# A change to a kernel

A Trainium2 kernel in raw Bass for eight cores. Each change is traced through the code before it is run; then its result is given, and at the end why.

## The inputs

From the reference program:

~~~python
D_MODEL = 1024
BATCH = 4
SEQ = 4096
DEPTH = 1
DEC_BATCH = 32
DEC_SEQ = 8
PAST_LEN = 8192
PAGE_SIZE = 128
N_DA_HEADS = 4
DA_DK = 64
DA_DV = 128
DA_WIDTH = N_DA_HEADS * DA_DV
QK_WIDTH = N_DA_HEADS * 2 * DA_DK
N_SG_GROUPS = 4
SG_CH = (D_MODEL - DA_WIDTH) // N_SG_GROUPS
SG_WIDTH = N_SG_GROUPS * SG_CH
CHUNK = 128
IN_WIDTH = 2 * QK_WIDTH + DA_WIDTH + 2 * SG_WIDTH
MIX_WIDTH = DA_WIDTH + SG_WIDTH
N_BUCKETS = 32
MAX_DISTANCE = 128
Q_BLOCK = 128
N_EXPERT_GROUPS = 4
EXPERTS_PER_GROUP = 4
N_EXPERTS = N_EXPERT_GROUPS * EXPERTS_PER_GROUP
TOP_K_IN_GROUP = 2
D_EXPERT = 512
N_MOD = 6
EPS = 1e-6
def setup_inputs(seed: int = 0) -> dict:
    key = jax.random.key(seed)
    ks = jax.random.split(key, 32)
    n_pages = PAST_LEN // PAGE_SIZE
    n_pool = (DEC_BATCH * n_pages * 5) // 4
    f32 = jnp.float32
    def nrm(k, shape, s):
        return jax.random.normal(k, shape, f32) * s
    page_table = jax.random.permutation(ks[6], n_pool)[:DEC_BATCH * n_pages]
    page_table = page_table.reshape(DEC_BATCH, n_pages).astype(jnp.int32)
    return {
        'x_prompt': nrm(ks[0], (BATCH, SEQ, D_MODEL), 1.0),
        'x_sample': nrm(ks[1], (DEC_BATCH, DEC_SEQ, D_MODEL), 1.0),
        'c_prompt': nrm(ks[2], (BATCH, D_MODEL), 1.0),
        'c_sample': nrm(ks[3], (DEC_BATCH, D_MODEL), 1.0),
        'cache_k': nrm(ks[4], (n_pool, DEPTH, PAGE_SIZE, N_DA_HEADS, 2 * DA_DK), 1.0),
        'cache_v': nrm(ks[5], (n_pool, DEPTH, PAGE_SIZE, N_DA_HEADS, DA_DV), 1.0),
        'page_table': page_table,
        'w_ada': nrm(ks[7], (DEPTH, D_MODEL, N_MOD * D_MODEL), 0.5 * D_MODEL ** -0.5),
        'b_ada': nrm(ks[8], (DEPTH, N_MOD * D_MODEL), 0.01),
        'w_in': nrm(ks[9], (DEPTH, D_MODEL, IN_WIDTH), D_MODEL ** -0.5),
        'w_o': nrm(ks[10], (DEPTH, MIX_WIDTH, D_MODEL), MIX_WIDTH ** -0.5),
        'lam_q1': nrm(ks[11], (DEPTH, DA_DK), 0.1),
        'lam_k1': nrm(ks[12], (DEPTH, DA_DK), 0.1),
        'lam_q2': nrm(ks[13], (DEPTH, DA_DK), 0.1),
        'lam_k2': nrm(ks[14], (DEPTH, DA_DK), 0.1),
        'g_subln': 1.0 + nrm(ks[15], (DEPTH, DA_DV), 0.02),
        'rel_bias': nrm(ks[16], (N_BUCKETS, N_DA_HEADS), 0.5),
        'g_sg_ln': 1.0 + nrm(ks[17], (DEPTH, N_SG_GROUPS, SG_CH), 0.02),
        'b_sg_ln': nrm(ks[18], (DEPTH, N_SG_GROUPS, SG_CH), 0.02),
        'w_s': nrm(ks[19], (DEPTH, N_SG_GROUPS, CHUNK, CHUNK), CHUNK ** -0.5),
        'b_s': 1.0 + nrm(ks[20], (DEPTH, N_SG_GROUPS, CHUNK), 0.1),
        'w_rg': nrm(ks[21], (DEPTH, D_MODEL, N_EXPERT_GROUPS), D_MODEL ** -0.5),
        'b_rg': nrm(ks[22], (DEPTH, N_EXPERT_GROUPS), 0.01),
        'w_re': nrm(ks[23], (DEPTH, D_MODEL, N_EXPERTS), D_MODEL ** -0.5),
        'b_re': nrm(ks[24], (DEPTH, N_EXPERTS), 0.01),
        'w_gate': nrm(ks[25], (DEPTH, N_EXPERTS, D_MODEL, D_EXPERT), D_MODEL ** -0.5),
        'w_up': nrm(ks[26], (DEPTH, N_EXPERTS, D_MODEL, D_EXPERT), D_MODEL ** -0.5),
        'w_down': nrm(ks[27], (DEPTH, N_EXPERTS, D_EXPERT, D_MODEL), D_EXPERT ** -0.5),
        'g_final': 1.0 + nrm(ks[28], (D_MODEL,), 0.02),
    }
~~~

## The kernel

This version passes the check below. Parts that the changes do not touch are left out, as marked.

~~~python
import numpy as np
import concourse.bass as bass
import concourse.mybir as mybir
F32 = mybir.dt.float32
BF16 = mybir.dt.bfloat16
I32 = mybir.dt.int32
AF = mybir.ActivationFunctionType
ALU = mybir.AluOpType
AX = mybir.AxisListType
_ESZ = {}
def _esz(dt):
    s = str(dt)
# ... lines 13 to 22 left out
def box(ap):
# ... lines 24 to 27 left out
    off = ap.offset
# ... lines 29 to 31 left out
    if tn.startswith('PSum'):
        f0 = (off % dims[0][0]) * esz
        end = f0 + (sum((c - 1) * abs(s) for s, c in dims[1:]) + 1) * esz
# ... lines 35 to 59 left out
class Prog:
# ... lines 61 to 113 left out
    def mm(self, out, lhsT, rhs, start=True, stop=True, **kw):
        return self._add('pe', 'c', lambda e: e.matmul(out, lhsT, rhs, start=start, stop=stop, **kw),
                         [lhsT, rhs], [out])
    def tr(self, out, in_, ident):
        return self._add('pe', 'c', lambda e: e.transpose(out, in_, ident), [in_, ident], [out])
    def act(self, out, in_, func, bias=0.0, scale=1.0, accum_out=None):
        rd = [in_]
        if not isinstance(bias, (int, float)):
            rd.append(bias)
        if not isinstance(scale, (int, float)):
            rd.append(scale)
        kw = {}
        if accum_out is not None:
            kw['accum_out'] = accum_out
        return self._add('act', 'c', lambda e: e.activation(out, in_, func, bias=bias, scale=scale, **kw),
                         rd, [out, accum_out])
    def ts(self, eng, out, in0, s1, s2=None, op0=ALU.mult, op1=None, accum_out=None):
        rd = [in0]
        if not isinstance(s1, (int, float)):
            rd.append(s1)
        if s2 is not None and not isinstance(s2, (int, float)):
            rd.append(s2)
        kw = {}
        if op1 is not None:
            kw['op1'] = op1
        if accum_out is not None:
            kw['accum_out'] = accum_out
        return self._add(eng, 'c', lambda e: e.tensor_scalar(out, in0, s1, s2, op0, **kw), rd, [out, accum_out])
    def tt(self, eng, out, in0, in1, op):
        return self._add(eng, 'c', lambda e: e.tensor_tensor(out, in0, in1, op), [in0, in1], [out])
    def stt(self, eng, out, in0, scalar, in1, op0, op1):
        rd = [in0, in1]
        if not isinstance(scalar, (int, float)):
            rd.append(scalar)
        return self._add(eng, 'c', lambda e: e.scalar_tensor_tensor(out, in0, scalar, in1, op0, op1), rd, [out])
    def copy(self, eng, out, in_):
        if eng == 'act':
            return self._add('act', 'c', lambda e: e.copy(out, in_), [in_], [out])
        return self._add(eng, 'c', lambda e: e.tensor_copy(out, in_), [in_], [out])
    def red(self, eng, out, in_, op, axis=AX.X):
        return self._add(eng, 'c', lambda e: e.tensor_reduce(out, in_, axis, op), [in_], [out])
    def recip(self, out, in_):
        return self._add('dve', 'c', lambda e: e.reciprocal(out, in_), [in_], [out])
    def memset(self, eng, ap, val):
        return self._add(eng, 'c', lambda e: e.memset(ap, val), [], [ap])
    def dma(self, q, out, in_, extra_reads=(), **kw):
        kind = 'sw' if q == 'pool' else 'dma'
        return self._add(q, kind, lambda e: e.dma_start(out=out, in_=in_, **kw), [in_] + list(extra_reads), [out])
    def custom(self, eng, kind, fn, reads, writes):
        return self._add(eng, kind, fn, reads, writes)
    def emit(self):
# ... lines 165 to 202 left out
        for op in ops:
# ... lines 204 to 217 left out
            for key, val in need.items():
# ... lines 219 to 221 left out
                op.waits.append((key, val))
                nwaits += 1
        self.stats = dict(n_ops=len(ops), n_waits=nwaits, marked=dict(cnt), n_dma=dict(di))
        import contextlib
        with contextlib.ExitStack() as st:
            esem = {}
            for e in ['pe', 'act', 'dve', 'pool']:
                for k in range((cnt.get(e, 0) + EPOCH - 1) // EPOCH + 1):
                    esem[(e, k)] = st.enter_context(nc.semaphore('es_%s_%d' % (e, k)))
# ... lines 231 to 233 left out
            def run(e, eng):
# ... lines 235 to 243 left out
                if e == 'sp':
                    for s_, o in last_on_sem.items():
                        eng.wait_ge(dsem[s_], o.semval)
# ... lines 247 to 264 left out
D = 1024
EPS = 1e-6
LAM_INIT = 0.2
NCORES = 8
NEG = -30000.0
# ... lines 270 to 273 left out
def _pblk(t, pos):
    return (t // 2) * 4 + (t % 2) + 2 * pos
NT = 48
TPS = 12
def build_program(do_sample=True):
    nc = bass.Bass("TRN2", target_bir_lowering=False)
    def din(name, shape, dt=F32):
        return nc.dram_tensor(name, list(shape), dt, kind="ExternalInput").ap()
# ... lines 282 to 307 left out
    lstr_in = din("lstr", [128, 128], BF16)
    iotab_in = din("iotab", [128, 128], BF16)
    gfin_in = din("gfin", [1, D])
    ident_in = din("ident", [128, 128], BF16)
    identf_in = din("identf", [128, 128])
    sel_in = din("sel", [5, 160])
    if do_sample:
# ... lines 315 to 324 stand in the diff
    kp = dout("kp", [2048, 512])
    vp = dout("vp", [2048, 512])
    ks = dout("ks", [32, 512])
    vso = dout("vso", [32, 512])
    sgv = dout("sgv", [32, 512])
# ... lines 330 to 334 left out
    P = Prog(nc)
    with contextlib.ExitStack() as st:
      if True:
            def sb(name, shape, dt):
                return st.enter_context(nc.sbuf_tensor("s_" + name, list(shape), dt))
            A1 = sb("A1", [128, 52480], BF16)
            A2 = sb("A2", [128, 20480], BF16)
            idb = sb("idb", [128, 128], BF16)
            idf = sb("idf", [128, 128], F32)
            onesb = sb("onesb", [128, 128], BF16)
# ... lines 345 to 355 left out
            sml = sb("sml", [128, 64], F32)
            ssb = sb("ssb", [128, 64], F32)
            xt = [sb("xt%d" % i, [128, D], F32) for i in range(2)]
            sq = sb("sq", [128, D], BF16)
            cst = sb("cst", [128, 8], F32)
            xn = [sb("xn%d" % i, [128, D], BF16) for i in range(4)]
            W3 = sb("W3", [128, 13312], BF16)
            QT = A1[:, 0:8192].rearrange("p (h t) -> p h t", h=4)
            SGT = A1[:, 8192:16384].rearrange("p (g t) -> p g t", g=4)
# ... lines 365 to 371 stand in the diff
            SH2 = [A1[:, 16384 + i * 2048:16384 + (i + 1) * 2048].bitcast(F32) for i in range(4)]
            h2b = [A1[:, 24576 + i * 1024:24576 + (i + 1) * 1024] for i in range(2)]
            WST = [A1[:, i * 12288:(i + 1) * 12288] for i in range(4)]
            WIN = A2[:, 0:20480].rearrange("p (k n) -> p k n", k=8)
            WO = A2[:, 0:8192].rearrange("p (k n) -> p k n", k=8)
            RTALL = A2[:, 16384:16384 + 2048].bitcast(F32)
# ... lines 378 to 381 left out
            vst = W3[:, 5120:6144].bitcast(F32)
            k16 = W3[:, 6144:6656]
            uT = W3[:, 6656:7680].rearrange("p (g t) -> p g t", g=4)
            vln = W3[:, 7680:8704].bitcast(F32)
            vlb = W3[:, 8704:9216]
            sqv = W3[:, 9216:10240].bitcast(F32)
            gtmp = W3[:, 10240:11264].bitcast(F32)
# ... lines 389 to 396 stand in the diff
            x1b = W3[:, 2048:4096].bitcast(F32)
            xnf = W3[:, 4096:6144].bitcast(F32)
            tmpf = W3[:, 6144:8192].bitcast(F32)
            xg = [W3[:, i * 1024:(i + 1) * 1024] for i in range(3)]
            xT = [W3[:, 3072 + i * 1024:3072 + (i + 1) * 1024].rearrange("p (k t) -> p k t", k=8) for i in range(2)]
            hrow = [W3[:, 5120 + i * 512:5120 + (i + 1) * 512] for i in range(2)]
            hTt = [W3[:, 6144 + i * 512:6144 + (i + 1) * 512].rearrange("p (f t) -> p f t", f=4) for i in range(2)]
            silt = [W3[:, 7168 + i * 1024:7168 + (i + 1) * 1024].bitcast(F32) for i in range(2)]
            yst = [W3[:, 9216 + i * 2048:9216 + (i + 1) * 2048].bitcast(F32) for i in range(2)]
            pall = st.enter_context(nc.psum_tensor("pb", [128, 4096], F32))
            pb = [pall[:, i * 512:(i + 1) * 512] for i in range(8)]
            pbi = [0]
            nbanks = [8]
            def nextbank():
                b = pb[pbi[0] % nbanks[0]]
                pbi[0] += 1
                return b
# ... lines 414 to 427 left out
            def pcopy(eng, out, in_):
                if eng == 'act':
                    P.act(out, in_, AF.Copy)
                else:
                    P.copy(eng, out, in_)
# ... lines 433 to 453 left out
            neglam = sml[:, 5:6]
            P.ts('dve', sml[:, 9:10], sml[:, 8:9], 1.0 - LAM_INIT, None, op0=ALU.mult)
            gsubc = sml[:, 9:10]
# ... lines 457 to 466 left out
            scs = xt[1][0:5, :]
            P.act(scs, cint, AF.Silu)
            b0 = nextbank()
            for kc in range(8):
                P.tr(b0[:, kc * 5:(kc + 1) * 5], scs[:, kc * 128:(kc + 1) * 128], idf[0:5, 0:5])
            scT = sq[:, 0:40].rearrange("p (k r) -> p k r", k=8)
# ... lines 473 to 478 stand in the diff
                P.dma('pool', wa, w_ada[:, n * 256:(n + 1) * 256].rearrange("(k p) n -> p k n", p=128))
                P.dma('sp', bac[0:5, 0:256], b_ada[:, n * 256:(n + 1) * 256].to_broadcast([5, 256]))
                bk = nextbank()
                for kc in range(8):
                    P.mm(bk[0:5, 0:256], scT[:, kc, :], wa[:, kc, :], start=(kc == 0), stop=(kc == 7))
# ... lines 484 to 512 left out
            for i in range(5):
                for h in range(4):
                    col = (i * 4 + h) * 128
# ... lines 516 to 527 left out
            def ln_groups(ps, rows, out_f32, out_bf):
# ... lines 529 to 532 left out
                pv = ps.rearrange("p (g c) -> p g c", g=4)
# ... lines 534 to 547 left out
                P.copy('dve', out_bf, out_f32)
            nbanks[0] = 7
            bNorm = pb[7]
            def prepass(e):
# ... lines 552 to 557 stand in the diff
                for i in range(n // 128):
                    for h in range(4):
                        c = col + i * 4 + h
                        P.mm(bNorm[:, c:c + 1], v[:, h, i * 128:(i + 1) * 128], onesb[:, 0:1])
            for g in range(8):
# ... lines 563 to 577 left out
                for j in range(4):
                    pblk = g * 4 + j
# ... lines 580 to 601 left out
                for hh in range(2):
                    bk = nextbank()
                    for h2 in range(2):
                        h = hh * 2 + h2
                        for dk in range(8):
                            P.mm(bk[:, h2 * 256:(h2 + 1) * 256], WIN[:, dk, h * 128:(h + 1) * 128], hT[:, dk, 0:256],
                                 start=(dk == 0), stop=(dk == 7))
# ... lines 609 to 615 stand in the diff
                        gi = hh * 2 + h2
                        for dk in range(8):
                            P.mm(bk[:, h2 * 256:(h2 + 1) * 256], WIN[:, dk, 1536 + gi * 128:1536 + (gi + 1) * 128], hT[:, dk, 0:256],
                                 start=(dk == 0), stop=(dk == 7))
                    pcopy(evac_eng(), uT[:, hh * 2:hh * 2 + 2, :], bk[:].rearrange("p (h t) -> p h t", h=2))
# ... lines 621 to 644 left out
            SK = sb("SK", [128, 4, 32], BF16)
            SVs = [xn[1 + s_ // 2][0:8, (s_ % 2) * 512:(s_ % 2 + 1) * 512] for s_ in range(4)]
            SQ = sb("SQ", [128, 4, 32], BF16)
# ... lines 648 to 681 left out
            for dk in range(8):
                P.mm(bk[0:32, :], hT[:, dk, 0:32], WIN[:, dk, 2048:2560], start=(dk == 0), stop=(dk == 7))
            ln_groups(bk[0:32, :], 32, vln[0:32, :], vlb[0:32, :])
            P.dma('sp', sgv, vln[0:32, :])
            bk2 = nextbank()
            for gi in range(4):
# ... lines 688 to 695 stand in the diff
            bk = nextbank()
# ... lines 697 to 774 stand in the diff
                for half in range(2):
                    bk = nextbank()
                    for fc in range(8):
                        P.mm(bk[0:rows, :], mT_chunks[fc], WO[:, fc, half * 512:(half + 1) * 512], start=(fc == 0), stop=(fc == 7))
# ... lines 779 to 805 left out
            lstr = A1[:, 32768:32896]
            iotab = A1[:, 32896:33024]
            P.dma('sp', rc, rconst_in)
            P.dma('sp', lstr, lstr_in)
            P.dma('sp', iotab, iotab_in)
            for t in range(16):
# ... lines 812 to 965 stand in the diff
            gfinA = xn[0][:].bitcast(F32)
            gfinB = xn[1][:].bitcast(F32)
            P.dma('sp', gfinA, gfin_in[:, 0:512].to_broadcast([128, 512]))
            P.dma('sp', gfinB, gfin_in[:, 512:1024].to_broadcast([128, 512]))
            RB = A2[:, 0:8192]
            HL = A1[:, 26624:26624 + 34 * 2 * NT].rearrange("p (i k t) -> p i k t", k=2, t=NT)
            routed = router(P, LG, RW, RB, HL, rc, lstr, iotab, onesb, nextbank)
            w1, w2, slots, tok, widx = routed
            def gather(dst, table, col, skip):
                kw = dict(bounds_check=2047, oob_is_err=False) if skip else {}
                P.custom('pool', 'sw',
                         lambda e: e.indirect_dma_start(out=dst, out_offset=None, in_=table,
                                                        in_offset=bass.IndirectOffsetOnAxis(ap=col, axis=0), **kw),
                         [col, table], [dst])
# ... lines 980 to 985 left out
            def x_turn(i):
                bv = banks['X'][0][:].bitcast(BF16)
# ... lines 988 to 999 left out
            def h_turn(i):
                bv = banks['H'][0][:].bitcast(BF16)
# ... lines 1002 to 1039 left out
            FB = [[A1[:, (j * 5 + k) * 2048:(j * 5 + k + 1) * 2048].bitcast(F32) for k in range(5)] for j in range(3)]
# ... lines 1041 to 1046 left out
            def finalize(blk):
                rows = 128 if blk < 16 else 32
                Gt = G2p if blk < 16 else G2s
                y1, y2, xb, t_, o_ = [a_[0:rows, :] for a_ in FB[blk % 3]]
# ... lines 1051 to 1072 left out
def router(P, LG, RW, RB, hl, rc, lstr, iotab, onesb, nextbank):
    B = 17
    at = [0]
# ... lines 1076 to 1129 left out
    P.mm(Rv, lstr, M, start=True, stop=False)
# ... lines 1131 to 1140 left out
    tiles = buf(16)
# ... lines 1142 to 1148 left out
    pos = buf(B * 16).rearrange("p (b e) -> p b e", e=16)
# ... lines 1150 to 1162 left out
    same = buf(NT)
# ... lines 1164 to 1194 left out
def _t5_bucket_np(n):
    n = np.maximum(n, 0)
    nf = np.maximum(n, 1).astype(np.float32)
    large = 16 + (np.log(nf / 16) / np.log(128 / 16) * 16).astype(np.int32)
    large = np.minimum(large, 31)
    return np.where(n < 16, n, large)
_CACHE = {}
DO_SAMPLE = True
def kernel(x_prompt, x_sample, c_prompt, c_sample, cache_k, cache_v, page_table,
# ... lines 1204 to 1206 left out
    A = lambda a: np.ascontiguousarray(np.asarray(a))
    x_prompt = A(x_prompt); x_sample = A(x_sample)
    rel_bias = A(rel_bias)
# ... lines 1210 to 1212 left out
    nc, P = _CACHE[key]
# ... lines 1214 to 1261 left out
    shared = dict(
        w_ada=A(w_ada)[0], b_ada=A(b_ada), w_in=A(w_in)[0], w_o=A(w_o)[0], lam4=lam4,
        gsub=np.ascontiguousarray(A(g_subln).reshape(128, 1)),
        b31=np.ascontiguousarray(rel_bias[31:32, :]),
        gsg=A(g_sg_ln).reshape(1, 512), bsg=A(b_sg_ln).reshape(1, 512),
        wsT=wsT, tril=tril, wsS=wsS, trilS=trilS, bs=bs0.reshape(1, 512), bsS=bsS,
        wr=wr, br=br, w_exp=w_exp, rconst=rconst, lstr=lstr, iotab=iotab,
        gfin=A(g_final).reshape(1, D), ident=ident, identf=identf, sel=sel,
    )
# ... lines 1271 to 1291 stand in the diff
        b, cpar = c // 2, c % 2
        order = []
        for g in range(8):
            order += [_own_block(cpar, 2 * g), _own_block(cpar, 2 * g + 1),
                      _partner_block(cpar, 2 * g), _partner_block(cpar, 2 * g + 1)]
        xb = x_prompt[b].reshape(32, 128, D)
# ... lines 1298 to 1312 left out
        m.update(xp=xpc, xs=np.ascontiguousarray(x_sample[4 * c:4 * c + 4].reshape(32, D)), cin=cinc, biasg=bg, maskg=mg)
# ... lines 1314 to 1340 left out
~~~

## The check

Each version is built for the chip and then run in the instruction-level simulator with its race detector on. The run must end, and the outputs must be finite and agree with the reference within bounds. A version can fail by a data race, a semaphore race, a deadlock, NaN or inf, wrong values, a read of memory that it has not written, or a refusal by the build. The simulator fills memory that was never written with NaN and refuses most reads of bytes that still belong to an earlier tile. The race detector takes semaphore waits and drains, with what follows from them, as order. Queue order serves between TensorE's matmuls and transposes, except in the row-tile case below; on another engine it does not order a compute instruction's write after an earlier compute instruction's read, whatever the distance. It also counts as data races, when nothing orders them, two engines on one PSUM bank and 32-partition quadrant, reads included; two matmuls from different row tiles of one tiling mode into one bank and quadrant; and two Pool instructions in which different Q7 cores both read or both write the same 16 partitions, the cores being counted from each operand's start partition. A wait on an engine's compute instruction covers its earlier compute instructions. Most reads of SBUF or PSUM bytes last written under another tensor's name are refused, padding included.

## Change 1, to the kernel above

~~~diff
--- before.py
+++ after.py
@@ -315,10 +315,11 @@
         cache_k = din("cache_k", [2560 * 128, 512])
         cache_v = din("cache_v", [2560 * 128, 512])
         pt_in = din("pt", [128, 64], I32)
-        sbias_in = din("sbias", [128, 136])
-        smask_in = din("smask", [128, 136])
-        sb31_in = din("sb31", [128, 1])
-        dsel_in = din("dsel", [128, 64])
+        sbias_in = din("sbias", [128, 256])
+        snew_in = din("snew", [8, 128])
+        sb31_in = din("sb31", [1, 64])
+        dsel_in = din("dsel", [64, 64])
+        blk_in = din("blkm", [32, 512], BF16)
         pidx_in = din("pidx", [128, 1])
     yp = dout("yp", [2048, D])
     ys = dout("ys", [32, D])
@@ -365,7 +366,6 @@
             KT = A1[:, 16384:32768].rearrange("p (h t) -> p h t", h=4)
             VS = A1[:, 32768:49408].rearrange("p (b h c) -> p b h c", b=32, h=4)
             TAIL = A1[:, 49408:52480].bitcast(F32)
-            AO = A2[:, 8192:16384].rearrange("p (t h c) -> p t h c", t=16, h=4)
             gsgB = TAIL[:, 0:512]
             bsgB = TAIL[:, 512:1024]
             bsB = TAIL[:, 1024:1536]
@@ -389,8 +389,13 @@
             wach = [W3[:, 4096 + i * 2048: 4096 + (i + 1) * 2048].rearrange("p (k n) -> p k n", k=8) for i in range(2)]
             mrow = W3[:, 0:512].bitcast(F32)
             bac = W3[:, 512:1024].bitcast(F32)
-            PT = [W3[:, i * 1024:(i + 1) * 1024].rearrange("p (m q) -> p m q", m=2) for i in range(6)]
-            ep = [W3[:, 6144 + i * 512:6144 + (i + 1) * 512].bitcast(F32) for i in range(8)]
+            PT = [W3[:, i * 1024:(i + 1) * 1024].rearrange("p (m q) -> p m q", m=4) for i in range(4)]
+            gt_b = [W3[:, 4096 + i * 2048:4096 + (i + 1) * 2048].rearrange("p (r d) -> p r d", r=4) for i in range(2)]
+            epo = [W3[:, 8192 + i * 256:8192 + (i + 1) * 256].bitcast(F32) for i in range(8)]
+            epe = [W3[:, 10240 + i * 16:10240 + (i + 1) * 16].bitcast(F32) for i in range(8)]
+            epa = [W3[:, 10368 + i * 516:10368 + (i + 1) * 516].bitcast(F32) for i in range(2)]
+            ept = W3[:, 11400:11656].bitcast(F32)
+            epq = W3[:, 11656:11912].bitcast(F32)
             aoT = [W3[:, 8192 + i * 512:8192 + (i + 1) * 512].rearrange("p (h t) -> p h t", h=4) for i in range(2)]
             nsq = W3[:, 11264:13312]
             h2Tf = W3[:, 0:2048].bitcast(F32).rearrange("p (k t) -> p k t", k=8)
@@ -473,6 +478,7 @@
             P.copy('dve', scT, b0[:, 0:40].rearrange("p (k r) -> p k r", k=8))
             selt = sml[0:5, 16:16 + 0]
             selsb = sb("selsb", [5, 160], F32)
+            SMB = sb("SMB", [32, 512], BF16)
             P.dma('sp', selsb[:], sel_in)
             for n in range(24):
                 wa = wach[n % 2]
@@ -552,6 +558,7 @@
                 P.dma('pool', wbscr[e * 128:(e + 1) * 128, :].rearrange("p (a b) -> p a b", a=6),
                       w_exp[e * 128:(e + 1) * 128, :].rearrange("p (a b) -> p a b", a=6),
                       extra_reads=[KT[:, 3, (e % 8) * 512:(e % 8 + 1) * 512]])
+            ppi = [0]
             def norms(src, t0, n, col):
                 v = nsq[:, 0:4 * n].rearrange("p (h t) -> p h t", h=4)
                 P.tt('dve', v, src[:, :, t0:t0 + n], src[:, :, t0:t0 + n], ALU.mult)
@@ -609,7 +616,11 @@
                     pcopy(evac_eng(), QT[:, hh * 2:hh * 2 + 2, t0:t0 + 256], bk[:].rearrange("p (h t) -> p h t", h=2))
                 norms(KT, g * 512, 512, g * 16)
                 norms(QT, t0, 256, 128 + g * 8)
-                prepass(g)
+                prepass(ppi[0])
+                ppi[0] += 1
+                if g % 2:
+                    prepass(ppi[0])
+                    ppi[0] += 1
                 for hh in range(2):
                     bk = nextbank()
                     for h2 in range(2):
@@ -688,8 +699,6 @@
                 P.mm(bk2[:, gi * 32:(gi + 1) * 32], vlb[0:32, gi * 128:(gi + 1) * 128], wtsS[0:32, gi, :])
             P.tt('dve', gtmp[:, 0:128], bk2[:, 0:128], bsSB[:], ALU.add)
             P.tt('dve', SGS[:], gtmp[:, 0:128].rearrange("p (g t) -> p g t", g=4), uT[:, :, 0:32], ALU.mult)
-            for e in range(8, 16):
-                prepass(e)
             mx = sscols(4)
             P.red('dve', mx[:, 0:1], bNorm[:, 0:128], ALU.max)
             P.red('dve', mx[:, 1:2], bNorm[:, 128:192], ALU.max)
@@ -697,78 +706,245 @@
             P.tr(bk[0:2, 0:128], mx[:, 0:2], idf[:])
             P.red('dve', cst[0:2, 1:2], bk[0:2, 0:128], ALU.max)
             P.ts('dve', cst[0:2, 2:3], cst[0:2, 1:2], -1.02 / 16.0, None, op0=ALU.mult)
-            P.memset('dve', cst[0:2, 3:4], 1.0)
+            P.memset('dve', cst[:, 3:4], 1.0)
             bk = nextbank()
             P.mm(bk[:, 0:1], cst[0:2, 3:4].to_broadcast([2, 128]), cst[0:2, 2:3])
             negC = cst[:, 4:5]
             P.copy('dve', negC, bk[:, 0:1])
             units = []
-            for c in range(4):
+            for c in range(8):
                 for h in range(4):
-                    for u in range(4 * c + 4):
+                    for u in range(2 * c + 2):
+                        sp_list = []
                         for pos in range(2):
-                            sp_list = []
-                            if u >= 4 * c:
-                                sp_list.append(((u - 4 * c) * 128, 1 + u % 2 if pos else 0))
-                            if pos == 0 and 4 * c <= u + 1 < 4 * c + 4:
-                                sp_list.append(((u + 1 - 4 * c) * 128, 3 + (u + 1) % 2))
-                            units.append((c, h, u, pos, sp_list))
+                            if u >= 2 * c:
+                                sp_list.append((pos, (u - 2 * c) * 128, 1 + u % 2 if pos else 0))
+                            if pos == 0 and 2 * c <= u + 1 < 2 * c + 2:
+                                sp_list.append((pos, (u + 1 - 2 * c) * 128, 3 + (u + 1) % 2))
+                        units.append((c, h, u, sp_list))
             def s_stage(j):
-                c, h, u, pos, sp_list = units[j]
-                pblk, col0 = _pblk(u, pos), max(u - 4 * c, 0) * 128
-                ps_ = pall[:, (j % 2) * 1024:(j % 2 + 1) * 1024].rearrange("p (m q) -> p m q", m=2)
-                pt_ = PT[j % 6]
-                for m in range(2):
-                    P.mm(ps_[:, m, col0:512], KT[m * 64:(m + 1) * 64, h, pblk * 128:(pblk + 1) * 128],
-                         QT[m * 64:(m + 1) * 64, h, c * 512 + col0:(c + 1) * 512])
-                P.act(pt_[:, :, col0:512], ps_[:, :, col0:512], AF.Exp, bias=negC, scale=0.125)
-                for (a, idx) in sp_list:
-                    P.tt('dve', pt_[:, :, a:a + 128], pt_[:, :, a:a + 128],
+                c, h, u, sp_list = units[j]
+                col0 = max(u - 2 * c, 0) * 128
+                ps_ = pall[:, (j % 2) * 1024:(j % 2 + 1) * 1024].rearrange("p (m q) -> p m q", m=4)
+                pt_ = PT[j % 4]
+                for pos in range(2):
+                    pblk = _pblk(u, pos)
+                    for m in range(2):
+                        P.mm(ps_[:, pos * 2 + m, col0:256], KT[m * 64:(m + 1) * 64, h, pblk * 128:(pblk + 1) * 128],
+                             QT[m * 64:(m + 1) * 64, h, c * 256 + col0:(c + 1) * 256])
+                P.act(pt_[:, :, col0:256], ps_[:, :, col0:256], AF.Exp, bias=negC, scale=0.125)
+                for (pos, a, idx) in sp_list:
+                    P.tt('dve', pt_[:, pos * 2:pos * 2 + 2, a:a + 128], pt_[:, pos * 2:pos * 2 + 2, a:a + 128],
                          EB[:, idx, h:h + 1, :].to_broadcast([128, 2, 128]), ALU.mult)
             epi = [0]
             def epilogue(c, h, qb):
-                acc = pb[4 + qb][:, 0:258].rearrange("p (m x) -> p m x", m=2)
-                t_, o_ = ep[(epi[0] % 4) * 2][:, 0:128], ep[(epi[0] % 4) * 2][:, 128:256]
-                q_ = ep[(epi[0] % 4) * 2 + 1][:, 0:128]
-                e_ = ep[(epi[0] % 4) * 2 + 1][:, 128:136]
+                k = epi[0]
                 epi[0] += 1
+                av = epa[k % 2]
+                P.copy('dve', av[:, 0:258], pb[4 + qb][:, 0:258])
+                acc = av[:, 0:258].rearrange("p (m x) -> p m x", m=2)
+                o_, e_ = epo[k % 8], epe[k % 8]
                 P.recip(e_[:, 0:2], acc[:, :, 128])
                 P.tt('dve', e_[:, 2:3], e_[:, 1:2], neglam, ALU.mult)
-                P.ts('dve', t_, acc[:, 0, 0:128], e_[:, 0:1], None, op0=ALU.mult)
-                P.stt('dve', o_, acc[:, 1, 0:128], e_[:, 2:3], t_, ALU.mult, ALU.add)
-                P.tt('dve', q_, o_, o_, ALU.mult)
-                P.red('dve', e_[:, 3:4], q_, ALU.add)
+                P.ts('dve', ept, acc[:, 0, 0:128], e_[:, 0:1], None, op0=ALU.mult)
+                P.stt('dve', o_, acc[:, 1, 0:128], e_[:, 2:3], ept, ALU.mult, ALU.add)
+                P.tt('dve', epq, o_, o_, ALU.mult)
+                P.red('dve', e_[:, 3:4], epq, ALU.add)
                 P.ts('dve', e_[:, 4:5], e_[:, 3:4], 1.0 / 128, EPS, op0=ALU.mult, op1=ALU.add)
                 P.tt('pool', e_[:, 5:6], e_[:, 4:5], cst[:, 0:1], ALU.pow)
-                return (AO[:, c * 4 + qb, h, :], o_, e_[:, 5:6])
+                t = c * 2 + qb
+                return (QT[:, h, t * 128:(t + 1) * 128], o_, e_[:, 5:6])
             def scale_out(item):
                 P.ts('dve', item[0], item[1], item[2], None, op0=ALU.mult)
             late = []
             def av_stage(j):
-                c, h, u, pos, sp_list = units[j]
-                pblk, r = _pblk(u, pos), max(u - 4 * c, 0)
-                first = (u == 0 and pos == 0)
-                pt_ = PT[j % 6]
-                for qb in range(r, 4):
+                c, h, u, sp_list = units[j]
+                r = max(u - 2 * c, 0)
+                pt_ = PT[j % 4]
+                for qb in range(r, 2):
                     acc = pb[4 + qb]
-                    end = (u == 4 * c + qb and pos == 1)
-                    for m in range(2):
-                        P.mm(acc[:, m * 129:(m + 1) * 129], pt_[:, m, qb * 128:(qb + 1) * 128], VS[:, pblk, h, 0:129],
-                             start=(first and m == 0), stop=(end and m == 1))
-                if late:
-                    scale_out(late.pop(0))
-                if u >= 4 * c and pos == 1:
-                    late.append(epilogue(c, h, r))
+                    for pos in range(2):
+                        pblk = _pblk(u, pos)
+                        for m in range(2):
+                            P.mm(acc[:, m * 129:(m + 1) * 129], pt_[:, pos * 2 + m, qb * 128:(qb + 1) * 128],
+                                 VS[:, pblk, h, 0:129], start=(u == 0 and pos == 0 and m == 0),
+                                 stop=(u == 2 * c + qb and pos == 1 and m == 1))
+                if u >= 2 * c:
+                    late.append((j + 4, epilogue(c, h, r)))
+                while late and late[0][0] <= j:
+                    scale_out(late.pop(0)[1])
+            SAO = sb("SAO", [128, 4, 32], BF16)
+            def sample_steps():
+                S_all = A2[:, 0:8192].bitcast(F32).rearrange("p (t c) -> p t c", c=64)
+                gt_f = [A2[:, 8192 + i * 4096:8192 + (i + 1) * 4096].bitcast(F32) for i in range(3)]
+                KTp = [A1[:, 49408 + i * 1024:49408 + (i + 1) * 1024].rearrange("p (x t) -> p x t", x=8) for i in range(2)]
+                SBT = xn[0][:, 0:512].bitcast(F32).rearrange("p (r c) -> p r c", r=4)
+                SBN = xn[0][:, 512:768].bitcast(F32)
+                dsl = xn[0][:, 768:896].bitcast(F32)
+                Dm = xn[0][:, 896:960].bitcast(F32)
+                oc = xn[3][:, 512:768].bitcast(F32)
+                QB = xn[3][:, 0:256].rearrange("p (s h c) -> p s h c", s=4, h=4)
+                blkm = SMB[0:32, :]
+                tmp = [xt[0][:, i * 512:(i + 1) * 512] for i in range(2)]
+                MXP = xt[1][:, 0:512].rearrange("p (t c) -> p t c", c=64)
+                mx, MB, Snew, dg, b31r, oq = [xt[1][:, 512 + i * 64:576 + i * 64] for i in range(6)]
+                osb = xt[1][:, 896:1024]
+                sm2 = sml[:, 24:40]
+                Pn = xn[3][:, 256:320]
+                idx = xn[3][:, 320:448].bitcast(I32)
+                ptb = xn[3][:, 768:896].bitcast(I32)
+                ck4 = cache_k.rearrange("(a r) d -> a (r d)", r=4)
+                cv4 = cache_v.rearrange("(a r) d -> a (r d)", r=4)
+                P.dma('sp', ptb, pt_in)
+                P.dma('sp', sm2[:, 0:1], pidx_in)
+                P.dma('sp', b31r, sb31_in.to_broadcast([128, 64]))
+                P.dma('sp', SBT.rearrange("p r c -> p (r c)"), sbias_in)
+                P.dma('sp', SBN[0:8, :], snew_in)
+                P.dma('sp', dsl[0:64, :], dsel_in)
+                P.dma('sp', blkm, blk_in)
+                P.ts('dve', idx, ptb, 32.0, sm2[:, 0:1], op0=ALU.mult, op1=ALU.add)
+                bb = b31r.rearrange("p (a c) -> p a c", a=1)
+                P.tt('dve', SBT, SBT, bb.to_broadcast([128, 4, 64]), ALU.subtract)
+                P.tt('dve', SBN[0:8, 0:64], SBN[0:8, 0:64], b31r[0:8, :], ALU.subtract)
+                P.tt('dve', SBN[0:8, 0:64], SBN[0:8, 0:64], SBN[0:8, 64:128], ALU.add)
+                P.stt('dve', Dm[0:64, :], dsl[0:64, 32:64], neglam[0:64, :], dsl[0:64, 0:32], ALU.mult, ALU.add)
+                P.memset('dve', QB, 0.0)
+                P.memset('dve', Snew, -1e30)
+                for h in range(4):
+                    P.copy('dve', QB[0:64, :, h, 0:8], SQ[0:64, h, :].rearrange("p (s q) -> p s q", s=4))
+                    P.copy('dve', QB[64:128, :, h, 8:16], SQ[64:128, h, :].rearrange("p (s q) -> p s q", s=4))
+                bK, bS = pb[6], pb[7]
+                groups = [(t, s_ * 16 + G) for s_ in range(4) for t in (ck4, cv4) for G in range(16)]
+                def gather(n):
+                    if n >= len(groups):
+                        return
+                    table, col = groups[n]
+                    dst = gt_f[n % 3]
+                    off = bass.IndirectOffsetOnAxis(ap=idx[:, col:col + 1], axis=0)
+                    P.custom('pool', 'sw',
+                             lambda e: e.indirect_dma_start(out=dst, out_offset=None, in_=table, in_offset=off),
+                             [idx[:, col:col + 1]], [dst])
+                def cast(n):
+                    if n >= len(groups):
+                        return
+                    P.copy('dve', gt_b[n % 2], gt_f[n % 3].rearrange("p (r d) -> p r d", r=4))
+                    gather(n + 3)
+                for n in range(3):
+                    gather(n)
+                yield 0.0
+                cast(0)
+                gn = 0
+                for s_ in range(4):
+                    for k in range(33):
+                        if k < 32:
+                            if k % 2 == 0:
+                                cast(gn + 1)
+                            gb = gt_b[gn % 2]
+                            bkv = bK[:].bitcast(BF16)
+                            for x in range(8):
+                                P.tr(bkv[:, x * 128:(x + 1) * 128],
+                                     gb[:, (k % 2) * 2 + x // 4, (x % 4) * 128:(x % 4 + 1) * 128], idb[:])
+                            pcopy('act' if k % 2 else 'dve', KTp[k % 2], bkv.rearrange("p (x t) -> p x t", x=8))
+                            gn += k % 2
+                        if k >= 1:
+                            q = k - 1
+                            for x in range(8):
+                                o = (q % 4) * 128 + x * 16
+                                P.mm(bS[:, o:o + 16], KTp[q % 2][:, x, :], QB[:, s_, x % 4, :])
+                            if q % 4 == 3:
+                                ch = q // 4
+                                Sc = S_all[:, ch * 8:(ch + 1) * 8, :]
+                                P.act(Sc, bS.rearrange("p (t c) -> p t c", c=64), AF.Copy, scale=0.125)
+                                if ch == 7:
+                                    lv = S_all[96:128, 60:64, :]
+                                    P.tt('dve', lv, lv, SBT[96:128], ALU.add)
+                                P.red('dve', MXP[:, ch, :], Sc.rearrange("p t c -> p c t"), ALU.max)
+                        yield 1.0
+                    for h in range(4):
+                        P.mm(bS[0:8, h * 16:(h + 1) * 16], SK[:, h, s_ * 8:(s_ + 1) * 8], QB[:, s_, h, :])
+                    P.act(Snew[0:8, :], bS[0:8, 0:64], AF.Copy, scale=0.125)
+                    P.tt('dve', Snew[0:8, :], Snew[0:8, :], SBN[0:8, 0:64], ALU.add)
+                    P.red('dve', mx, MXP.rearrange("p t c -> p c t"), ALU.max)
+                    P.tt('dve', mx, mx, Snew, ALU.max)
+                    yield 0.3
+                    P.tr(bK[0:64, 0:128], mx, idf[:])
+                    P.red('dve', sm2[0:64, 1:2], bK[0:64, 0:128], ALU.max)
+                    P.ts('dve', dg[0:64, :], idf[0:64, 0:64], sm2[0:64, 1:2], None, op0=ALU.mult)
+                    yield 0.3
+                    P.mm(bK[:, 0:64], cst[0:64, 3:4].to_broadcast([64, 128]), dg[0:64, :])
+                    P.copy('dve', MB, bK[:, 0:64])
+                    yield 0.3
+                    def probs(ch):
+                        Sc = S_all[:, ch * 8:(ch + 1) * 8, :]
+                        t_ = tmp[ch % 2].rearrange("p (t c) -> p t c", c=64)
+                        P.tt('dve', t_, Sc, MB.rearrange("p (a c) -> p a c", a=1).to_broadcast([128, 8, 64]), ALU.subtract)
+                        P.act(A2[:, ch * 1024:ch * 1024 + 512], tmp[ch % 2], AF.Exp)
+                    probs(0)
+                    P.tt('dve', oq[0:8, :], Snew[0:8, :], MB[0:8, :], ALU.subtract)
+                    P.act(Pn[0:8, :], oq[0:8, :], AF.Exp)
+                    yield 0.3
+                    for t in range(0, 64, 2):
+                        if t % 8 == 0 and t + 8 < 64:
+                            probs(t // 8 + 1)
+                        if t % 4 == 0:
+                            cast(gn + 1)
+                        for tt_ in (t, t + 1):
+                            o = (tt_ // 8) * 1024 + (tt_ % 8) * 64
+                            pv = A2[:, o:o + 64]
+                            P.mm(bS[0:64, :], pv, gt_b[gn % 2][:, tt_ % 4, :], start=(tt_ == 0), stop=False)
+                            P.mm(bK[0:64, 0:1], pv, onesb[:, 0:1], start=(tt_ == 0), stop=False)
+                        if t % 4 == 2:
+                            gn += 1
+                        yield 0.6
+                    P.mm(bS[0:64, :], Pn[0:8, :], SVs[s_], start=False, stop=True)
+                    P.mm(bK[0:64, 0:1], Pn[0:8, :], onesb[0:8, 0:1], start=False, stop=True)
+                    P.recip(sm2[0:64, 2:3], bK[0:64, 0:1])
+                    On = tmp[0][0:64, :]
+                    P.ts('dve', On, bS[0:64, :], sm2[0:64, 2:3], None, op0=ALU.mult)
+                    yield 0.5
+                    P.mm(bK[0:32, :], Dm[0:64, :], On)
+                    ob = tmp[1][0:32, :]
+                    P.tt('dve', ob, bK[0:32, :], blkm, ALU.mult)
+                    P.red('dve', oc[0:32, :], ob.rearrange("p (h d) -> p d h", h=4), ALU.add)
+                    P.tt('dve', osb[0:32, :], oc[0:32, :], oc[0:32, :], ALU.mult)
+                    P.red('dve', sm2[0:32, 3:4], osb[0:32, :], ALU.add)
+                    P.ts('dve', sm2[0:32, 4:5], sm2[0:32, 3:4], 1.0 / 128, EPS, op0=ALU.mult, op1=ALU.add)
+                    P.tt('pool', sm2[0:32, 5:6], sm2[0:32, 4:5], cst[0:32, 0:1], ALU.pow)
+                    yield 0.5
+                    P.ts('dve', osb[0:32, :], oc[0:32, :], sm2[0:32, 5:6], None, op0=ALU.mult)
+                    yield 0.3
+                    P.tr(bK[:, 0:32], osb[0:32, :], idf[0:32, 0:32])
+                    P.ts('dve', SAO[:, :, s_ * 8:(s_ + 1) * 8], bK[:, 0:32].rearrange("p (h q) -> p h q", h=4), gsubc, None, op0=ALU.mult)
+                    yield 0.3
+            if do_sample:
+                steps = sample_steps()
+                next(steps)
+            else:
+                P.memset('dve', SAO[:], 0.0)
+                steps = iter(())
+            STEPS_TOTAL = 4 * (33 + 1.2 + 19.2 + 1.6)
+            uw = [1.0 if u < 2 * c + 1 else 0.6 for (c, h, u, sp) in units]
+            usum, done = 0.0, 0.0
             for j in range(len(units) + 2):
                 if j < len(units):
                     s_stage(j)
+                    usum += uw[j]
+                while done < STEPS_TOTAL * usum / sum(uw):
+                    d = next(steps, None)
+                    if d is None:
+                        break
+                    done += d
                 if j >= 2:
                     av_stage(j - 2)
+            for d in steps:
+                pass
             while late:
-                scale_out(late.pop(0))
+                scale_out(late.pop(0)[1])
             nbanks[0] = 8
             for k in range(8):
                 P.dma('pool', WO[:, k, :], w_o[k * 128:(k + 1) * 128, :])
+            for e in range(12, 16):
+                prepass(e)
             def b2_block(blk, rows, mT_chunks, x_src_ap, Gt, G2unused=None):
                 xb = xt[blk % 2]
                 P.dma('sp', xb[0:rows, :], x_src_ap)
@@ -812,154 +988,11 @@
                 bk = nextbank()
                 bv = bk[:].bitcast(BF16)
                 for h in range(4):
-                    P.tr(bv[:, h * 128:(h + 1) * 128], AO[:, t, h, :], idb[:])
+                    P.tr(bv[:, h * 128:(h + 1) * 128], QT[:, h, t * 128:(t + 1) * 128], idb[:])
                 P.ts('dve', aoT[t % 2], bv[:, 0:512].rearrange("p (h t) -> p h t", h=4), gsubc, None, op0=ALU.mult)
                 chunks = [aoT[t % 2][:, h, :] for h in range(4)] + [SGT[:, g, t * 128:(t + 1) * 128] for g in range(4)]
                 prow = _pblk(t, 0) * 128
                 b2_block(t, 128, chunks, xp[prow:prow + 128, :], G1p)
-            SAO = sb("SAO", [128, 4, 32], BF16)
-            if do_sample:
-                S_all = A1[:, 33792:33792 + 16400].bitcast(F32)
-                Pm = A1[:, 0:8200]
-                gt_f = [W3[:, i * 4096:(i + 1) * 4096].bitcast(F32).rearrange("p (r d) -> p r d", r=4) for i in range(2)]
-                gt_b = [W3[:, 8192 + i * 2048: 8192 + (i + 1) * 2048].rearrange("p (r d) -> p r d", r=4) for i in range(2)]
-                KTp = [A2[:, 8192 + i * 512: 8192 + (i + 1) * 512].rearrange("p (h t) -> p h t", h=4) for i in range(2)]
-                PTp = [A2[:, 9216 + i * 128: 9216 + (i + 1) * 128] for i in range(2)]
-                idx = A2[:, 9472:9600].bitcast(I32)
-                ptb = A2[:, 9984:10112].bitcast(I32)
-                SBT = A2[:, 10496:10768].bitcast(F32)
-                smk = A2[:, 10768:11040].bitcast(F32)
-                dsl = A2[:, 11040:11168].bitcast(F32)
-                Dm = A2[:, 11168:11232].bitcast(F32)
-                On = A2[:, 11232:11488].bitcast(F32)
-                osb = A2[:, 11488:11744].bitcast(F32)
-                PTn = A2[:, 11744:11872]
-                sm2 = A2[:, 11872:11936].bitcast(F32)
-                QB = xn[3][:, 0:512].rearrange("p (s h c) -> p s h c", s=4, h=4)
-                ck4 = cache_k.rearrange("(a r) d -> a (r d)", r=4)
-                cv4 = cache_v.rearrange("(a r) d -> a (r d)", r=4)
-                P.dma('sp', ptb, pt_in)
-                P.dma('sp', sm2[:, 0:1], pidx_in)
-                P.dma('sp', sm2[:, 1:2], sb31_in)
-                P.dma('sp', SBT, sbias_in)
-                P.dma('sp', smk, smask_in)
-                P.dma('sp', dsl, dsel_in)
-                P.ts('dve', idx, ptb, 32.0, sm2[:, 0:1], op0=ALU.mult, op1=ALU.add)
-                P.ts('dve', SBT, SBT, sm2[:, 1:2], None, op0=ALU.subtract)
-                P.tt('dve', SBT, SBT, smk, ALU.add)
-                P.stt('dve', Dm, dsl[:, 32:64], neglam, dsl[:, 0:32], ALU.mult, ALU.add)
-                P.memset('dve', QB, 0.0)
-                for h in range(4):
-                    P.copy('dve', QB[0:64, :, h, 0:8], SQ[0:64, h, :].rearrange("p (s q) -> p s q", s=4))
-                    P.copy('dve', QB[64:128, :, h, 8:16], SQ[64:128, h, :].rearrange("p (s q) -> p s q", s=4))
-                nbanks[0] = 7
-                bO = pb[7]
-                def gather(dst, table, col):
-                    off = bass.IndirectOffsetOnAxis(ap=idx[:, col:col + 1], axis=0)
-                    P.custom('pool', 'sw',
-                             lambda e: e.indirect_dma_start(out=dst, out_offset=None, in_=table, in_offset=off),
-                             [idx[:, col:col + 1]], [dst])
-                def tp(h):
-                    return dict(tile_position=(0, 96)) if h == 3 else {}
-                gi = [0]
-                ki2 = [0]
-                for s_ in range(4):
-                    ktps = {}
-                    bSs = {}
-                    cur = {}
-                    def k_stage(t):
-                        G, r = t // 4, t % 4
-                        if r == 0:
-                            gf = gt_f[gi[0] % 2]
-                            gb = gt_b[gi[0] % 2]
-                            gi[0] += 1
-                            gather(gf.rearrange("p r d -> p (r d)"), ck4, s_ * 16 + G)
-                            P.copy('dve', gb, gf)
-                            cur['b'] = gb
-                        gb = cur['b']
-                        ktp = KTp[ki2[0] % 2]
-                        ki2[0] += 1
-                        bkT = nextbank()
-                        bkv = bkT[:].bitcast(BF16)
-                        for h in range(4):
-                            P.tr(bkv[:, h * 128:(h + 1) * 128], gb[:, r, h * 128:(h + 1) * 128], idb[:])
-                        P.act(ktp, bkv[:, 0:512].rearrange("p (h t) -> p h t", h=4), AF.Copy)
-                        ktps[t] = ktp
-                    def sc_stage(t):
-                        G, r = t // 4, t % 4
-                        ktp = ktps.pop(t)
-                        if r == 0:
-                            bSs[G] = nextbank()
-                        bS_ = bSs[G]
-                        for h in range(4):
-                            P.mm(bS_[32 * h:32 * h + 32, r * 128:(r + 1) * 128], QB[:, s_, h, :], ktp[:, h, :], **tp(h))
-                        if r == 3:
-                            P.act(S_all[:, G * 512:(G + 1) * 512], bS_[:], AF.Copy, scale=0.125)
-                            del bSs[G]
-                    k_stage(0)
-                    for t in range(1, 64):
-                        k_stage(t)
-                        sc_stage(t - 1)
-                    sc_stage(63)
-                    bS = nextbank()
-                    for h in range(4):
-                        P.mm(bS[32 * h:32 * h + 32, 0:8], QB[:, s_, h, :], SK[:, h, s_ * 8:(s_ + 1) * 8], **tp(h))
-                    P.act(S_all[:, 8192:8200], bS[:, 0:8], AF.Copy, scale=0.125)
-                    lastv = S_all[:, 7680:8192].rearrange("p (r c) -> p r c", r=4)[:, :, 96:128]
-                    P.tt('dve', lastv, lastv, SBT[:, 0:128].rearrange("p (r c) -> p r c", r=4), ALU.add)
-                    P.tt('dve', S_all[:, 8192:8200], S_all[:, 8192:8200], SBT[:, 128:136], ALU.add)
-                    P.red('dve', sm2[:, 4:5], S_all, ALU.max)
-                    P.ts('dve', sm2[:, 5:6], sm2[:, 4:5], -1.0, None, op0=ALU.mult)
-                    P.act(Pm, S_all, AF.Exp, bias=sm2[:, 5:6], scale=1.0, accum_out=sm2[:, 6:7])
-                    P.recip(sm2[:, 7:8], sm2[:, 6:7])
-                    pv = {}
-                    def p_stage(t):
-                        G, r = t // 4, t % 4
-                        if r == 0:
-                            gf = gt_f[gi[0] % 2]
-                            gb = gt_b[gi[0] % 2]
-                            gi[0] += 1
-                            gather(gf.rearrange("p r d -> p (r d)"), cv4, s_ * 16 + G)
-                            P.copy('dve', gb, gf)
-                            cur['b'] = gb
-                        gb = cur['b']
-                        ptp = PTp[ki2[0] % 2]
-                        ki2[0] += 1
-                        bP = nextbank()
-                        bPv = bP[:].bitcast(BF16)
-                        P.tr(bPv[:, 0:128], Pm[:, t * 128:(t + 1) * 128], idb[:])
-                        P.act(ptp, bPv[:, 0:128], AF.Copy)
-                        pv[t] = (ptp, gb, r)
-                    def av2_stage(t):
-                        ptp, gb, r = pv.pop(t)
-                        for h in range(4):
-                            P.mm(bO[32 * h:32 * h + 32, 0:128], ptp[:, 32 * h:32 * h + 32], gb[:, r, h * 128:(h + 1) * 128],
-                                 start=(t == 0), stop=False, **tp(h))
-                    p_stage(0)
-                    for t in range(1, 64):
-                        p_stage(t)
-                        av2_stage(t - 1)
-                    av2_stage(63)
-                    bP = nextbank()
-                    bPv = bP[:].bitcast(BF16)
-                    P.tr(bPv[0:8, 0:128], Pm[:, 8192:8200], idb[:])
-                    P.act(PTn[0:8, :], bPv[0:8, 0:128], AF.Copy)
-                    for h in range(4):
-                        P.mm(bO[32 * h:32 * h + 32, 0:128], PTn[0:8, 32 * h:32 * h + 32], SVs[s_][:, h * 128:(h + 1) * 128],
-                             start=False, stop=True, **tp(h))
-                    P.ts('dve', On, bO[:, 0:128], sm2[:, 7:8], None, op0=ALU.mult)
-                    bC = nextbank()
-                    P.mm(bC[0:32, 0:128], Dm, On)
-                    P.act(sq[0:32, 0:128], bC[0:32, 0:128], AF.Square, accum_out=sm2[0:32, 8:9])
-                    P.act(sm2[0:32, 9:10], sm2[0:32, 8:9], AF.Sqrt, bias=EPS, scale=1.0 / 128)
-                    P.recip(sm2[0:32, 10:11], sm2[0:32, 9:10])
-                    P.ts('dve', osb[0:32, :], bC[0:32, 0:128], sm2[0:32, 10:11], None, op0=ALU.mult)
-                    bT = nextbank()
-                    P.tr(bT[:, 0:32], osb[0:32, :], idf[0:32, 0:32])
-                    P.ts('dve', SAO[:, :, s_ * 8:(s_ + 1) * 8], bT[:, 0:32].rearrange("p (h q) -> p h q", h=4), gsubc, None, op0=ALU.mult)
-                nbanks[0] = 8
-            else:
-                P.memset('dve', SAO[:], 0.0)
             chunks = [SAO[:, h, :] for h in range(4)] + [SGS[:, g, :] for g in range(4)]
             P.memset('dve', LG[:, 16, :], 0.0)
             b2_block(16, 32, chunks, xs, G1s)
@@ -1271,21 +1304,21 @@
     if DO_SAMPLE:
         shared['cache_k'] = A(cache_k).reshape(2560 * 128, 512)
         shared['cache_v'] = A(cache_v).reshape(2560 * 128, 512)
-        pp = np.arange(128)
-        hh = pp // 32
-        q_of = (pp % 32) % 8
-        cc = np.arange(136)
-        kk_of = (np.minimum(cc, 127) % 32) * 4 + np.minimum(cc, 127) // 32
-        dist_s = np.where(cc[None, :] < 128, 128 + q_of[:, None] - kk_of[None, :], q_of[:, None] - (cc[None, :] - 128))
-        shared['sbias'] = np.ascontiguousarray(rel_bias[_t5_bucket_np(dist_s), hh[:, None]]).astype(f32)
-        shared['smask'] = np.where(dist_s >= 0, 0.0, NEG).astype(f32)
-        shared['sb31'] = np.ascontiguousarray(rel_bias[31, hh][:, None]).astype(f32)
-        dsel = np.zeros((128, 64), f32)
+        qc = np.arange(64) % 8
+        hc = np.arange(64) // 16
+        tok_of = (np.arange(128) % 32)[:, None, None] * 4 + np.arange(4)[None, :, None]
+        shared['sbias'] = np.ascontiguousarray(rel_bias[_t5_bucket_np(128 + qc - tok_of), hc]).astype(f32).reshape(128, 256)
+        dn = qc[None, :] - np.arange(8)[:, None]
+        shared['snew'] = np.ascontiguousarray(np.concatenate(
+            [rel_bias[_t5_bucket_np(dn), hc[None, :]], np.where(dn >= 0, 0.0, NEG)], axis=1)).astype(f32)
+        shared['sb31'] = np.ascontiguousarray(rel_bias[31, hc][None]).astype(f32)
+        dsel = np.zeros((64, 64), f32)
         for h in range(4):
             for q in range(8):
-                dsel[h * 32 + q, h * 8 + q] = 1.0
-                dsel[h * 32 + 8 + q, 32 + h * 8 + q] = 1.0
+                dsel[h * 16 + q, h * 8 + q] = 1.0
+                dsel[h * 16 + 8 + q, 32 + h * 8 + q] = 1.0
         shared['dsel'] = dsel
+        shared['blkm'] = (np.arange(32)[:, None] // 8 == np.arange(512)[None, :] // 128).astype(ml_dtypes.bfloat16)
         shared['pidx'] = (np.arange(128) % 32).astype(f32).reshape(128, 1)
     in_maps = []
     for c in range(NCORES):
~~~

### Trace

1. The diff, in order.
- Inputs: `sbias` [128,256], `snew` [8,128], `sb31` [1,64], `dsel` [64,64]; `blkm` is new. `smask` goes.
- `AO` goes; its A2 range is reused.
- W3: `PT` is 4 slots viewed `m=4`; `gt_b`, `epo`, `epe`, `epa`, `ept`, `epq` replace `ep`.
- `SMB`, 1 KiB per partition, is added.
- `prepass` is counted by `ppi`: 12 calls in the g loop, 4 after the attention.
- `memset` of `cst[:, 3:4]` covers all partitions.
- Attention units go from 512 queries and one `pos` to 256 queries and both `pos`. `s_stage` keeps PSUM banks 0-3; accumulators are banks 4 and 5.
- The epilogue copies the accumulator to `epa` and its result lands in QT.
- Sample attention becomes a generator on banks 6 and 7, interleaved with prompt units.
- The transposes read QT; the old sample block goes.
- Host arrays match the new inputs.

2. W3 layout. `PT` takes 0..4096, `gt_b` 4096..8192, `epo` 8192..10240, `epe` 10240..10368, `epa` 10368..11400, `ept` 11400..11656, `epq` 11656..11912. All lie below 13312 and none overlap. `epa` has 516 bf16 elements, or 258 fp32, which is what `av[:, 0:258]` needs. `nsq` overlaps the tail but its last use precedes this phase.

3. A2 layout. `S_all` is 8192 bf16, or 4096 fp32 = 64 × 64. Three `gt_f` of 4096 end at 20480, the end of A2. `WIN` is read there earlier under the same tensor. WO is loaded only after `for d in steps: pass`. The tracker behind Prog is left out, but these are ordinary overlaps of operands it is given.

4. Prepass count. For g = 0..7, one call each plus one for g = 1, 3, 5, 7: indices 0..11. The later loop covers 12..15. All sixteen experts are copied once.

5. Unit list. For c=0: u=0,1. For c=7: u=0..15. At c=0,u=0 the special entries are (0,0,0), (0,128,4), (1,0,1). At u=1: col0=128, entries (0,128,0), (1,128,2). The index form agrees with the old one, with `2*c` in place of `4*c`. Values follow the old scheme.

6. `s_stage` PSUM addresses. `ps_ = pall[:, (j % 2) * 1024:(j % 2 + 1) * 1024].rearrange("p (m q) -> p m q", m=4)`. For j=0 this is columns 0..1023, so q=256 and the four slices are 0..255, 256..511, 512..767, 768..1023. A bank is 512 fp32 columns. Slices 0 and 1 are therefore both in bank 0, slices 2 and 3 both in bank 1.
The writes are `P.mm(ps_[:, pos * 2 + m, col0:256], KT[m * 64:(m + 1) * 64, ...], QT[m * 64:(m + 1) * 64, ...])`. At pos=0, m=0: operands on partitions 0..63, output bank 0 columns 0..255. At pos=0, m=1: operands on partitions 64..127, output bank 0 columns 256..511. Both outputs span all 128 partitions, hence all four quadrants.

7. Do those two matmuls come from different row tiles? K is 64, and the row position follows from the operands' SBUF start partition, 0 against 64, as the Trainium skill says in "TensorE: Matmul & The Clock Gate". Both use the same 64-row mode with 128 output columns. They are different row tiles of one tiling mode.
The old view with `m=2` had q=512: m=0 fell in bank 0 and m=1 in bank 1. The separation by bank is gone with this diff.

8. Does anything order them? In the printed call nothing stands between m=0 and m=1 but the next issue on PE. The page "PSUM — Partial Sum Buffer" states that two TensorE writes from different row tiles into one bank and quadrant collide, and software must synchronise them. Queue order does not serve across row tiles of one tiling mode into one bank and quadrant under the check. The columns are disjoint, so a tracker working on exact bytes sees no overlap. Whether the left-out part of `box` widens a PSUM range to its bank, and whether a PE-to-PE wait is then drawn, is in lines not printed. The printed lines supply no wait.

9. Trips. j=0: bank 0 gets row tiles 0 and 64, bank 1 likewise. j=1: col0=128, bank 2 gets columns 128..255 and 384..511 from two row tiles, bank 3 the same. The last unit, c=7,h=3,u=15, repeats that. The pair recurs in every unit, so it does not depend on a rare schedule.

10. Accumulators. Bank 4 gets start only at u=0, pos=0, m=0; the m=1 group starts with bits clear and overwrites. All have K=128, one row tile. The epilogue copies before the next head's start=True writes; an ordinary RAW/WAR pair for the tracker.

11. QT overwritten as output. Is block t of head h still needed as a query? The last unit for (c,h) is u=2c+1. The epilogue at index j of `av_stage` runs when `s_stage(j+2)` has been issued, and the scale comes at j+4. Blocks 2c and 2c+1 of that head are no longer used by any later score. Eight `epo` slots outlast the delay.

12. Sample banks. `bK` is bank 6, `bS` bank 7; `nextbank` is not called in the loop. `bNorm` in bank 7 is last read before, by the `mx` reductions. Score columns are (q%4)·128 + x·16, up to 511. The value sums use separate banks for O and for the denominator, so neither start clears the other. The closing K=8 matmuls and the K=64 `Dm` matmul all start at partition 0, so no second row tile appears there.

13. Sample data. `Snew` is filled with -1e30 on all partitions before rows 0..7 are overwritten, so `mx` is defined. `MXP` receives chunks 0..7 at q%4==3. With `lv` at tiles 60..63, partitions 96..127 are the last page's rows; `sbias` matches by (p%32)·4+r. `probs` writes bf16 over half of its own already-read chunk, and `o=(tt_//8)*1024+(tt_%8)*64` matches.

14. Gather depth. Groups n, n+1, n+2 are in flight on 3 `gt_f`; `cast(n)` reads slot n%3 before `gather(n+3)`. Key casts come at even k, value casts at t%4==0, 16 each per sequence: 128 groups in total. `gn` advances once per group.

15. Engine rules. `pow` on Pool uses SBUF only. Only one PSUM tensor input appears in each Vector op. The space growth is 1 KiB and the total cannot be formed from the printed lines.

16. Weighing. Address maps, gather counts and accumulation flags close. The fault met first is in step 6: the very first unit writes bank 0 from row tiles 0 and 64 with no printed wait, and every later unit repeats such a pair in one bank. The remaining doubt is a wait drawn by left-out Prog code. The forecast is a data race on a PSUM bank.

Verdict before the run: it fails with a data race (chance of passing: 13 in 100).

### Result

The version failed with a data race.

~~~text
PsumBankConflict: PSUM bank conflict (core 0): PE WRITE(pb) and the earlier PE WRITE(pb) both use PSUM bank 0, partitions 0-31, and nothing orders them: the earlier instruction is PE instruction #2163 and engine PE is only synchronized with PE instructions through #2161. PSUM collision: two Tensor Engine matmuls from different row tiles (stationary operands at SBUF partitions 0 and 64, tiling mode 64x128) write the same PSUM bank quadrant (partitions 0-127 and 0-127) without ordering. The PE array runs different row tiles of one tiling mode concurrently; on trn2 this is NRT error 1004 (PSUM_COLLISION) at 4 or more fp32 columns per matmul and silently wrong sums at 1-2 columns.
Prior Instruction I-2514 :  PE Matmult out=[dt.float32@pb_set:[[4096, 128], [1, 256]]] in=[dt.bfloat16@s_A1_set:[[52480, 64], [1, 256]], dt.bfloat16@s_A1_set+16384:[[52480, 64], [1, 128]]] start_tensor_calc=True stop_tensor_calc=True tile_size=(64, 128) tile_position=(0, 0) 
Current Instruction I-2515 :  PE Matmult out=[dt.float32@pb_set+256:[[4096, 128], [1, 256]]] in=[dt.bfloat16@s_A1_set+3358720:[[52480, 64], [1, 256]], dt.bfloat16@s_A1_set+3375104:[[52480, 64], [1, 128]]] start_tensor_calc=True stop_tensor_calc=True tile_size=(64, 128) tile_position=(64, 0)  update:S[es_pe_0]++1
~~~

## Trying a fix

Steps 6 to 8 found this fault. `I-2514` at `tile_position=(0, 0)` writes `pb` columns 0 to 255, and `I-2515` at `(64, 0)` writes from `pb_set+256`: `m=0` and `m=1` of `pos=0`, both in bank 0, with PE synchronized only through #2161. Slice `m * 2 + pos` separates them by bank.

~~~diff
--- before.py
+++ after.py
@@ -726,4 +726,5 @@
                 c, h, u, sp_list = units[j]
                 col0 = max(u - 2 * c, 0) * 128
+                pm = W3[:, (j % 4) * 1024:(j % 4 + 1) * 1024].rearrange("p (m s q) -> p m s q", m=2, s=2)
                 ps_ = pall[:, (j % 2) * 1024:(j % 2 + 1) * 1024].rearrange("p (m q) -> p m q", m=4)
                 pt_ = PT[j % 4]
@@ -731,9 +732,9 @@
                     pblk = _pblk(u, pos)
                     for m in range(2):
-                        P.mm(ps_[:, pos * 2 + m, col0:256], KT[m * 64:(m + 1) * 64, h, pblk * 128:(pblk + 1) * 128],
+                        P.mm(ps_[:, m * 2 + pos, col0:256], KT[m * 64:(m + 1) * 64, h, pblk * 128:(pblk + 1) * 128],
                              QT[m * 64:(m + 1) * 64, h, c * 256 + col0:(c + 1) * 256])
                 P.act(pt_[:, :, col0:256], ps_[:, :, col0:256], AF.Exp, bias=negC, scale=0.125)
                 for (pos, a, idx) in sp_list:
-                    P.tt('dve', pt_[:, pos * 2:pos * 2 + 2, a:a + 128], pt_[:, pos * 2:pos * 2 + 2, a:a + 128],
+                    P.tt('dve', pm[:, :, pos, a:a + 128], pm[:, :, pos, a:a + 128],
                          EB[:, idx, h:h + 1, :].to_broadcast([128, 2, 128]), ALU.mult)
             epi = [0]
@@ -767,5 +768,5 @@
                         pblk = _pblk(u, pos)
                         for m in range(2):
-                            P.mm(acc[:, m * 129:(m + 1) * 129], pt_[:, pos * 2 + m, qb * 128:(qb + 1) * 128],
+                            P.mm(acc[:, m * 129:(m + 1) * 129], pt_[:, m * 2 + pos, qb * 128:(qb + 1) * 128],
                                  VS[:, pblk, h, 0:129], start=(u == 0 and pos == 0 and m == 0),
                                  stop=(u == 2 * c + qb and pos == 1 and m == 1))
~~~

Row tile 0 now writes only banks 0 and 2, row tile 64 only banks 1 and 3, in every unit. The exponential keeps its flat order, and both readers of `PT` follow the new index, so values should hold. The strided view `pm` is new to the left-out `box`, which should take its span. No space is added. The first fault stopped the run at the attention's start, so a hidden fault in the sample steps remains the larger risk. Chance of passing: 74 in 100.

The patched version passed the check.

The run confirms that with slice `m * 2 + pos` the conflict is gone and the check's outputs hold, the sample steps included; the patched version was not run on a chip. The patch cures the fault by address alone: it gives up no part of the change. The forecast's words on `box` are a guess at left-out lines. No run tested a hunk alone; the three index changes belong together.

## Why change 1 failed

The deciding rule is on the Trainium skill's page "PSUM — Partial Sum Buffer" and in the message: different row tiles of one tiling mode may not write one bank and quadrant unordered, and disjoint columns do not help. Before the change, `m=2` with `q`=512 gave each m a bank of its own. A chip would be harmed: the page measured error 1004 at 4 or more columns, and these matmuls write 128 or 256.

The trace in hindsight. Steps 6 to 8 decided it, and they hold. Step 8 left open whether omitted Prog or `box` code draws a PE-to-PE wait; the message settles that none stood between these two matmuls. Steps 2, 3, 10 and 11 lean on the left-out tracker for ordering, and step 15 formed no space total. The patched version keeps the sample path, the gathers and the QT reuse, so the check accepts them.

To carry over. When a PSUM tile is re-viewed with narrower slices, recompute which bank each slice index falls in, and check that matmuls from different row tiles of one tiling mode, such as K=64 matmuls whose operands start at partitions 0 and 64, do not write one bank and quadrant with nothing that orders them.
